# A change to a kernel

A Trainium2 kernel in Tile. Each change is traced through the code before it is run; then its result is given, and at the end why.

## The inputs

From the reference program:

~~~python
D_MODEL = 1024
BATCH = 1
SEQ = 256
DEPTH = 1
SB_HEADS = 8
SB_HEAD_DIM = 64
SB_WIDTH = SB_HEADS * SB_HEAD_DIM
SB_BLOCK = 128
GLA_HEADS = 4
GLA_DK = 64
GLA_DV = 128
GLA_KW = GLA_HEADS * GLA_DK
GLA_VW = GLA_HEADS * GLA_DV
GLA_RANK = 16
GLA_TAU = 16.0
GLA_CHUNK = 64
D_FF = 2816
CONV_WIDTH = 3
EPS = 1e-6
IN_SIZES = (SB_WIDTH, SB_WIDTH, SB_WIDTH,
            GLA_KW, GLA_KW, GLA_VW, GLA_VW,
            GLA_RANK,
            D_MODEL, D_MODEL)
IN_TOTAL = sum(IN_SIZES)
D_POOL = D_MODEL // 2
POOL_WINDOWS = (2, 4, 8, 16)
N_POOL_GROUPS = len(POOL_WINDOWS)
POOL_GROUP_DIM = D_POOL // N_POOL_GROUPS
V_HEAD_DIM = 64
N_HEADS = (D_MODEL // 2) // V_HEAD_DIM
D_ATTN = N_HEADS * V_HEAD_DIM
D_MIX = D_POOL + D_ATTN
QK_NOPE_DIM = 64
QK_ROPE_DIM = 32
QK_DIM = QK_NOPE_DIM + QK_ROPE_DIM
Q_LORA_RANK = D_MODEL // 4
KV_LORA_RANK = D_MODEL // 8
ROPE_THETA = 10000.0
Q_BLOCK = 128
D_IN_PROJ = D_POOL + Q_LORA_RANK + KV_LORA_RANK + QK_ROPE_DIM
N_EXPERTS = 32
def setup_inputs(seed=0):
    out = dict(first_inputs(seed))
    for name, value in second_inputs(seed + 1).items():
        if name != "x":
            out[name + "_2"] = value
    return out
def setup_inputs(seed=0):
    import zlib
    import numpy as np
    out = dict(_drawn_inputs(seed))
    spreads = {}
    factors = {'b_gate': 2.955, 'conv_b': 3.005, 'b_gate_up_2': 8.0, 'b_down_2': 8.0, 'b_router_2': 3.091}
    for name, (base, spread) in spreads.items():
        noise = np.random.default_rng([zlib.crc32(name.encode()), seed]).standard_normal(out[name].shape)
        drawn = base * np.exp(spread * noise) if base else spread * noise
        out[name] = __import__('jax').numpy.asarray(drawn.astype(out[name].dtype))
    for name, factor in factors.items():
        out[name] = (out[name] * factor).astype(out[name].dtype)
    return out
~~~

## The kernel

This version passes the check below. Parts that the changes do not touch are left out, as marked.

~~~python
from contextlib import ExitStack
import numpy as np
import concourse.bass as bass
import concourse.tile as tile
from concourse import mybir
F32 = mybir.dt.float32
F32R = mybir.dt.float32r
BF16 = mybir.dt.bfloat16
I32 = mybir.dt.int32
U32 = mybir.dt.uint32
AF = mybir.ActivationFunctionType
OP = mybir.AluOpType
AX = mybir.AxisListType
PSUM = bass.MemoryType.PSUM
PE = mybir.EngineType.PE
P = 128
T = 256
D = 1024
DC = 8
NF = 22
NE = 32
CAP = 64
EPS = 1e-6
NEG = -1.0e30
RING_A = 3
RING_B = 2
RING_X = 2
RING_C = 4
RING = RING_A + RING_B + RING_X + RING_C
HOT = 16
HOT_FROM = 4
HOT_TO = 30
QSCALE = 96.0 ** -0.5
ALPHA = 1.702
LIMIT = 7.0
VEC = {}
# ... lines 37 to 42 left out
NVEC = _n
CST = {}
# ... lines 45 to 49 left out
NCST = _n
# ... lines 51 to 63 left out
TWO_PI = 6.283185307179586
MAGIC = 12582912.0
PI_LO = 3.1415925
TWO_PI_PARTS = (6.28125, 0.0019350051879882812, 3.0199159795074593e-07)
W_IN_ORDER = (("gqk", 1536), ("gv", 2048), ("sbq", 0), ("sbk", 512), ("sbv", 1024), ("gr", 2560),
# ... lines 69 to 72 left out
    def put(name, v):
        (a, b), m = (CST[name], c) if name in CST else (CS1[name], c1)
        m[:, a:b] = v
    put("suf", np.where(i[:, None] >= i[None, :], -1.0, 0.0))
    same = (i[:, None] // 64) == (i[None, :] // 64)
# ... lines 78 to 155 left out
def build(nc, tc, a, out, dump=lambda name, ap: None, upto=99):
    ctx = ExitStack()
    mm = nc.tensor.matmul
    act = nc.scalar.activation
    vtt = nc.vector.tensor_tensor
    vts = nc.vector.tensor_scalar
    stt = nc.vector.scalar_tensor_tensor
    with ctx:
        enter = ctx.enter_context
        enter(tc.manual_schedule(engines={PE, mybir.EngineType.SP}))
        cp = enter(tc.tile_pool(name="cp", bufs=1))
        ring = [enter(tc.tile_pool(name="ra", bufs=RING_A))] * RING_A
        rx = enter(tc.tile_pool(name="rx", bufs=RING_X))
        aux = enter(tc.tile_pool(name="aux", bufs=4, space=PSUM))
        front = ExitStack()
        fenter = front.enter_context
        mmp = fenter(tc.tile_pool(name="mm", bufs=4, space=PSUM))
        hls = [fenter(tc.tile_pool(name="hl", side="right", bufs=2))] * 2
        fc = fenter(tc.tile_pool(name="fc", side="right", bufs=1))
        rs = fenter(tc.tile_pool(name="rs", side="right", bufs=1))
        phase = ExitStack()
        ctx.push(phase)
        def table(name, after=None):
            phase.close()
            with tc.issue_after(after.ins) if after else ExitStack():
                pre = tc.keep_in_program_order(nc.scalar.preload_act_table_set(name))
            phase.enter_context(tc.issue_after(pre.ins if hasattr(pre, "ins") else pre))
        LNEXP = "natural_log_exp_and_others"
        table(LNEXP)
        def load(pool, name, shape, ap, rows=P):
            t = pool.tile(shape, F32, name=name)
            nc.sync.dma_start(out=t if rows == P else t[0:rows, :], in_=ap)
            return t
        def ring_tile():
            ring.append(ring.pop(0))
            return ring[-1].tile([P, 4096], F32, name="w")
        def wload(ap, n=4096):
            t = ring_tile()
            nc.sync.dma_start(out=t[:, :n], in_=ap)
            return t
# ... lines 196 to 209 left out
        def bank(pool, name):
            return pool.tile([P, 512], F32, name=name)
        xs = ExitStack()
        hl0 = hls[0]
        hls.append(xs.enter_context(tc.tile_pool(name="hx", side="right", bufs=1)))
        def hl_tiles(shape, name=""):
            hls.append(hls.pop(0))
            return [hls[-1].tile(shape, F32R, name=name + n) for n in ("hi", "lo")]
        xhl = rx.tile([P, 4096], F32, name="w")
        halves = [xhl[:, i * 2048:(i + 1) * 2048].rearrange("p (k t) -> p k t", k=DC).bitcast(F32R) for i in range(2)]
        xsq = rx.tile([P, 4096], F32, name="w")
# ... lines 221 to 228 left out
        gf2 = load(cp, "gf2", [P, 2 * DC], a["gf2"])
        cst1 = load(fc, "cst1", [P, NCS1], a["cst1"])
        def vec(name, j=0, n=1):
            s = VEC[name][0]
            return vecs[:, s + j:s + j + n]
        def const(name):
            (s, e), t = (CST[name], cst) if name in CST else (CS1[name], cst1)
            return t[:, s:e]
        def const2(name):
            s, e = CS2[name]
            return cst2[:, s:e]
        ident = const2("ident")
        ones = cp.tile([P, P], F32, name="ones")
        nc.vector.memset(ones, 1.0)
        def rstd(ps, n, name, y=None):
            u = rs.tile([P, T], F32, name="rs_u")
            l = rs.tile([P, T], F32, name="rs_l")
            if y is None:
                y = rs.tile([P, T], F32, name=name)
# ... lines 248 to 255 left out
        def split(src, n, name=""):
            hi, lo = hl_tiles([P, n], name)
            act(hi, src, AF.Copy)
            vtt(lo, src, hi[:].bitcast(F32), op=OP.subtract)
            return hi, lo
        def split3(src, k, n):
            hi, lo = hl_tiles([P, 1024])
            hv = hi[:].rearrange("p (k n) -> p k n", k=k)
            lv = lo[:].rearrange("p (k n) -> p k n", k=k)
            act(hv, src, AF.Copy)
            vtt(lv, src, hv.bitcast(F32), op=OP.subtract)
            return hv, lv
        def unit_b(ps, hv, lv, xh, xl, nk, k0=0, k1=None, start=True):
            ks = range(k0, nk if k1 is None else k1)
            for k in ks:
                mm(ps, hv[:, k, :], xh[:, k, :], start=start and k == 0, stop=False, skip_group_check=True)
                mm(ps, hv[:, k, :], xl[:, k, :], start=False, stop=False, skip_group_check=True)
            for k in ks:
                mm(ps, lv[:, k, :], xh[:, k, :], start=False, stop=k == nk - 1, skip_group_check=True)
# ... lines 275 to 315 left out
        def run(gen):
            for _ in gen:
                pass
        def fill(gens, n):
            for _ in range(n):
                while gens:
                    try:
                        next(gens[0])
                        break
                    except StopIteration:
                        gens.pop(0)
        def colsum(sq, nk, ps, start=True, stop=True):
            for k in range(nk):
                mm(ps, ones, sq[:, k, :], start=start and k == 0, stop=stop and k == nk - 1, skip_group_check=True)
# ... lines 330 to 338 left out
        ap1 = ats.enter_context(tc.tile_pool(name="ap1", side="right", bufs=1))
        tp = ats.enter_context(tc.tile_pool(name="tp", side="right", bufs=2))
        cst = load(ap1, "cst", [P, NCST], a["cst"])
        nones = ap1.tile([P, P], F32R, name="nones")
        suf = ap1.tile([P, P], F32R, name="suf")
# ... lines 344 to 348 left out
        def s2():
            return ap1.tile([P, 512], F32, name="s2", bufs=3)
# ... lines 351 to 353 left out
        gqk = ap1.tile([P, 4, T], F32, name="gqk")
        gq, gk = gqk[:, 0:2, :], gqk[:, 2:4, :]
        vv = ap1.tile([P, 4, 512], F32, name="vv")
        gv, sbv = vv[:, 0:2, :], vv[:, 2:4, :]
        qk = ap1.tile([P, 8, T], F32, name="qk")
        sbq, sbk = qk[:, 0:4, :], qk[:, 4:8, :]
        gr = ap1.tile([P, 4, T], F32, name="gr")
        gates = ap1.tile([P, 16, T], F32, name="gates")
        r0 = rs.tile([P, T], F32, name="r")
        rcol = fc.tile([P, 2], F32, name="rcol")
        r0b = r0[:].unsqueeze(1).to_broadcast([P, 2, T])
        def ev_cols(dst, scale=None):
            def f(j, ps):
                o, i = dst[:, 2 * j:2 * j + 2, :], ps[:].rearrange("p (a t) -> p a t", a=2)
                if scale is None:
                    vtt(o, i, r0b, op=OP.mult)
                else:
                    stt(o, i, scale, r0b, op0=OP.mult, op1=OP.mult)
            return f
        def ev_gqk(j, ps):
            ev_cols((gq, gk)[j], (0.125, None)[j])(0, ps)
        def ev_rows(dst):
            def f(tt, ps):
                act(dst[:, tt, :], ps, AF.Copy, scale=rcol[:, tt:tt + 1])
            return f
        def later(f):
            yield from f()
# ... lines 381 to 388 left out
        wgs = tuple(ap1.tile([P, DC, 16], F32R, name=n) for n in ("wgh", "wgl"))
# ... lines 390 to 393 left out
        gaT = ap1.tile([16, T], F32, name="gaT")
        vtt(gaT, gaps[:16, :T], r0[0:16, :], op=OP.mult)
        rps = bank(aux, "aux")
        for tt in range(2):
# ... lines 398 to 412 left out
        for tt in range(2):
# ... lines 414 to 417 left out
        ls = ap1.tile([P, 2, 256], F32, name="ls")
# ... lines 419 to 429 left out
        cums = ap1.tile([P, 2, 4, 64], F32, name="ls")
# ... lines 431 to 433 left out
        qdki = ap1.tile([P, 4, T], F32, name="qdki")
        qd, ki = qdki[:, 0:2, :], qdki[:, 2:4, :]
        ke = ap1.tile([P, 2, T], F32, name="ke")
        fl = lambda t: (t if isinstance(t, bass.AP) else t[:]).rearrange("p k t -> p (k t)")
        dec = ap1.tile([P, 2, 4], F32, name="dec")
        act(e1, cumf, AF.Exp)
        vtt(fl(qd), fl(gq), e1, op=OP.mult)
        e2 = s2()
        act(e2, cumf, AF.Exp, scale=-1.0)
        vtt(fl(ki), fl(gk), e2, op=OP.mult)
# ... lines 444 to 448 left out
        vtt(fl(ke), fl(gk), e3, op=OP.mult)
        fill(fillers, 2)
        gm = ap1.tile([P, 1, 128], I32, name="gm")
        nc.vector.tensor_copy(gm[:, 0, :], const("glamask"))
        attT = ap1.tile([P, 2, 4, 128], F32, name="attT")
        nc.gpsimd.memset(attT, 0.0)
        kps = bank(aux, "aux")
        for tt in range(2):
# ... lines 457 to 467 left out
        ket = ap1.tile([P, 2, 2, 128], F32, name="ls")
# ... lines 469 to 484 left out
        S = ap1.tile([P, 3, 2, 128], F32, name="S")
# ... lines 486 to 504 left out
        og_s = ap1.tile([P, 2, 2, T], F32, name="gqk")
        gsq = ap1.tile([P, 2, 512], F32, name="attT")
# ... lines 507 to 514 left out
        gl = ap1.tile([P, 2, 512], F32, name="qdki")
# ... lines 516 to 521 left out
        bmask = ap1.tile([P, 128], BF16, name="bmask")
        nc.vector.tensor_copy(bmask, const("sbmask"))
        bid = fc.tile([P, 128], BF16, name="bid")
        nc.vector.tensor_copy(bid, ident)
        sh = ap1.tile([P, 4, T], F32R, name="sh")
        sl = ap1.tile([P, 4, T], F32R, name="sl")
        fill(fillers, 5)
        def sb_z(h):
# ... lines 530 to 537 left out
            l = tp.tile([P, 512], F32, name="t1")[:, :384]
            sp = tp.tile([P, 512], F32, name="t2")[:, :384]
# ... lines 540 to 543 left out
            parts = [ap1.tile([P, 384], F32R, name="sph", bufs=2), tp.tile([P, 512], F32R, name="t3")[:, :384]]
# ... lines 545 to 548 left out
        def sb_c(z, parts):
            for i, sp in enumerate(parts):
                mm(z[:, 0:256], suf, sp[:, 0:256], start=False, stop=False, skip_group_check=True)
                mm(z[:, 128:256], nones, sp[:, 256:384], start=False, stop=False, skip_group_check=True)
                mm(z[:, 256:384], suf, sp[:, 256:384], start=False, stop=i == 1, skip_group_check=True)
            w = tp.tile([P, 512], F32, name="t3")[:, :384]
            sb_step.append(act(w, z[:, :384], AF.Exp))
            return w
        def sb_o(h, w, ops):
            o = ops[(h % 2) * 64:(h % 2) * 64 + 64, 0:256]
            mm(o, sbv[:, 0, h * 64:(h + 1) * 64], w[:, 0:256], start=True, stop=False, skip_group_check=True)
            mm(o[:, 128:256], sbv[:, 1, h * 64:(h + 1) * 64], w[:, 256:384], start=False, stop=True,
               skip_group_check=True)
        def sb():
            for p in range(4):
                zz = [sb_z(2 * p + i) for i in range(2)]
                yield
                ww = [sb_c(*v) for v in zz]
                yield
                o = bank(mmp, "mm")
                for i in range(2):
                    sb_o(2 * p + i, ww[i], o)
                act(sh[:, p, :], o[:, :T], AF.Copy)
                vtt(sl[:, p, :], o[:, :T], sh[:, p, :].bitcast(F32), op=OP.subtract)
                yield
        gh = ap1.tile([P, 4, T], F32R, name="gqk")
        glo = ap1.tile([P, 4, T], F32R, name="attT")
        def gla_gate(h):
            sg = s2()[:, 0:T]
            act(sg, gr[:, h, :], AF.Exp, scale=-1.0)
            nc.gpsimd.tensor_scalar(sg, sg, 1.0, None, op0=OP.add)
            nc.vector.reciprocal(sg, sg)
            nc.gpsimd.tensor_tensor(gr[:, h, :], gr[:, h, :], sg, op=OP.mult)
            o = gl[:, h % 2, (h // 2) * 256:(h // 2 + 1) * 256]
            stt(o, o, vec("gla_norm", h), gr[:, h, :], op0=OP.mult, op1=OP.mult)
            act(gh[:, h, :], o, AF.Copy)
            vtt(glo[:, h, :], o, gh[:, h, :].bitcast(F32), op=OP.subtract)
# ... lines 586 to 597 left out
        def branch_split(c2):
            return [split3(v[:, :, c2 * 256:(c2 + 1) * 256], 4, 256) for v in wv[::-1]][::-1]
        first = branch_split(0)
        table("silu_and_others")
        posi = ap1.tile([P, T], I32, name="posi")
        nc.sync.dma_start(out=posi, in_=a["pos"].to_broadcast([P, T]))
        rope = const("rope")
        cs = fc.tile([P, T], F32, name="cs")
# ... lines 606 to 620 left out
        bg2 = fc.tile([P, 16], F32, name="bg2")
        vts(bg2, vec("b_gate", 0, 16), 0.5, None, op0=OP.mult)
        dump("ogla", gh.bitcast(F32))
        yh = ap1.tile([P, DC, T], F32R, name="vv")
        yl = ap1.tile([P, DC, T], F32R, name="qk")
        for c2 in range(4):
# ... lines 627 to 634 left out
            ya = tp.tile([P, 512], F32, name="t1")
            yb = tp.tile([P, 512], F32, name="t2")
# ... lines 637 to 647 left out
        xq = tp.tile([P, 2, T], F32, name="t1")
        def ev_out(t0):
            def f(j, ps):
# ... lines 651 to 653 left out
                q = tp.tile([P, 2, T], F32, name="t3")
# ... lines 655 to 670 left out
        def ffn_split(w, i, done=()):
            v = w[:].rearrange("p (k n) -> p k n", k=DC)
            return tuple(zip(*[*done, *[split3(v[:, :, (2 * i + s) * 128:(2 * i + s + 1) * 128], DC, 128)
                                        for s in range(len(done), 2)]]))
# ... lines 675 to 684 left out
        ring.extend([enter(tc.tile_pool(name="rb", side="left", bufs=RING_B))] * RING_B)
        tp = xs.enter_context(tc.tile_pool(name="fp", side="right", bufs=2))
        table("gelu_apprx_tanh_and_others")
        acc = [bank(aux, "aux") for _ in range(4)]
        apad = [tp.tile([P, T + 2], F32, name="apad%d" % i, bufs=1) for i in range(2)]
# ... lines 690 to 692 left out
        def ffn_pair(j, hv, lv):
# ... lines 694 to 698 left out
            g = tp.tile([P, T], F32, name="ffg")
            vtt(g, ps[:, T:2 * T], rf, op=OP.mult)
            b = tp.tile([P, T], F32, name="ffb")
# ... lines 702 to 706 left out
            hi = tp.tile([P, T], F32R, name="ffh", bufs=4)
            lo = tp.tile([P, T], F32R, name="ffl", bufs=4)
# ... lines 709 to 711 left out
        def ffn_out(k, hv, lv, cs=range(8), first=False, last=False):
            hi, lo = actq[k]
            for c in cs:
                o = acc[c // 2][:, (c % 2) * T:(c % 2 + 1) * T]
                w1 = hv[:, c * 128:(c + 1) * 128]
                w2 = lv[:, c * 128:(c + 1) * 128]
                mm(o, w1, hi, start=first and c % 2 == 0, stop=False, skip_group_check=True)
                mm(o, w1, lo, start=False, stop=False, skip_group_check=True)
                mm(o, w2, hi, start=False, stop=last, skip_group_check=True)
# ... lines 721 to 745 left out
        bX = enter(tc.tile_pool(name="bX", side="left", bufs=1))
        bx = ExitStack()
        b2x = bx.enter_context(tc.tile_pool(name="b2x", side="left", bufs=1))
        X = bX.tile([P, DC, T], F32, name="X")
        vh = b2x.tile([P, DC, T], F32R, name="vh")
        vl = b2x.tile([P, DC, T], F32R, name="vl")
        gfa = fc.tile([P, DC], F32, name="gfa")
# ... lines 753 to 761 left out
        for c2 in range(4):
            q = tp.tile([P, 2, 2, T], F32, name="nsq", bufs=2)
# ... lines 764 to 767 left out
            for i in range(2):
                q_ = tp.tile([P, T], F32, name=("ffh", "ffl")[i], bufs=4)
                vtt(q_, q[:, i, 0, :], q[:, i, 1, :], op=OP.add)
                sums.append(q_)
        y12 = b2x.tile([P, 2, T], F32, name="y12")
        r1, r12 = y12[:, 0, :], y12[:, 1, :]
        r12b = r12.unsqueeze(1).to_broadcast([P, 2, T])
        def norms():
# ... lines 776 to 779 left out
            u12 = tp.tile([P, 2, T], F32, name="u12", bufs=1)
            l12 = tp.tile([P, 2, T], F32, name="l12", bufs=1)
# ... lines 782 to 794 left out
        def ev_qkv(j, ps):
            if j == 0:
                vtt(qkv["qkl"][:, 0:2, :], ps[:].rearrange("p (a t) -> p a t", a=2), r12b, op=OP.mult)
            else:
                vtt(qkv["qkl"][:, 2, :], ps[:, 0:T], r12, op=OP.mult)
                vtt(qkv["kr"], ps[0:64, T:2 * T], r12[0:64, :], op=OP.mult)
# ... lines 801 to 807 left out
        b2 = front.enter_context(tc.tile_pool(name="b2", side="right", bufs=1))
        b3x = ExitStack()
        b3 = b3x.enter_context(tc.tile_pool(name="b3", side="right", bufs=1))
# ... lines 811 to 817 left out
        qkl = qkv["qkl"] = b3.tile([P, 3, T], F32, name="qkl")
        krd = b3.tile([P, T], F32, name="kr")
        kr = qkv["kr"] = krd[0:64, :]
        run(head)
        upad = b2.tile([P, 4, T + 16], F32, name="pa")
        nc.gpsimd.memset(upad[:, :, 0:16], 0.0)
        def ev_u(j, ps):
            vtt(upad[:, 2 * j:2 * j + 2, 16:], ps[:].rearrange("p (a t) -> p a t", a=2), r12b, op=OP.mult)
        ufill = [tile_b(w2s[1], DC, vh, vl, ev_u)]
        fill(ufill, 1)
        q2 = b3.tile([P, 3, T], F32, name="diff")
# ... lines 829 to 832 left out
        ra = rb = b3.tile([P, 2, T], F32, name="pt")
# ... lines 834 to 851 left out
        q4 = b2x.tile([P, 8, T], F32, name="vh")
        k4 = b2x.tile([P, 8, T], F32, name="vl")
        for i in range(2):
            nc.vector.tensor_copy(k4[64:128, 4 * i:4 * i + 4, :], krd[64:128, :].unsqueeze(1).to_broadcast([64, 4, T]))
        V = b3.tile([P, 2, 512], F32, name="V")
# ... lines 857 to 874 left out
        for tt in range(2):
# ... lines 876 to 878 left out
        sA = b2.tile([P, 4, T + 16], F32, name="pb")
        sB = b3.tile([P, 4, T + 16], F32, name="pc")
        W = T + 16
# ... lines 882 to 886 left out
        tmp = b3.tile([P, 4, 16], F32, name="ptmp")
        diff = b3.tile([P, 4, T], F32, name="diff")
        yp = b3.tile([P, 4, T], F32, name="pc")
# ... lines 890 to 895 left out
        q3 = b2.tile([P, 4, T], F32, name="pb")
        mh = b2.tile([P, DC, T], F32R, name="wq")
        ml = [b2.tile([P, 4, T], F32R, name=n) for n in ("wkv", "pa")]
# ... lines 899 to 920 left out
        bmla = b3.tile([P, 128], BF16, name="bmla")
        nc.vector.tensor_copy(bmla, const("mlamask"))
        prt = {}
        def mla_s(h):
# ... lines 925 to 929 left out
            mx = b3.tile([P, 2], F32, name="mx", bufs=3)
# ... lines 931 to 933 left out
            if h % 2 == 0:
                prt[0] = b3.tile([P, 2, 384], F32, name=("qkl", "diff")[(h // 2) % 2])
            pr = prt[0][:, h % 2, :]
            sm = b3.tile([P, 2], F32, name="sm", bufs=3)
# ... lines 938 to 943 left out
        def mla_t(h, pr):
            ps = bank(mmp, "mm")
            for i in range(3):
                nc.tensor.transpose(ps[:, i * 128:(i + 1) * 128], pr[:, i * 128:(i + 1) * 128], ident)
            pt = b3.tile([P, 384], F32, name=("pt", "wpool")[h % 2])
            nc.scalar.copy(pt, ps[:, 0:384])
            return pt
        def mla_o(p, pts):
            ops = bank(mmp, "mm")
            for st_ in range(2):
                for i in range(2):
                    h = 2 * p + i
                    o = ops[i * 64:i * 64 + 64, 128 * st_:256]
                    mm(o, V[:, st_, h * 64:(h + 1) * 64], pts[i][:, 256 * st_:256 + 128 * st_], start=st_ == 0,
                       stop=st_ == 1, skip_group_check=True)
            act(q3[:, p, :], ops[:, 0:T], AF.Square)
            act(mh[:, 4 + p, :], ops[:, 0:T], AF.Copy, scale=vec("out_attn", p))
            stt(ml[1][:, p, :], ops[:, 0:T], vec("out_attn", p), mh[:, 4 + p, :].bitcast(F32),
                op0=OP.mult, op1=OP.subtract)
        prs_done = [False]
        def heads():
            prs, pts = {}, {}
            for i in range(8 + 4):
# ... lines 967 to 970 left out
                if 0 <= i - 2 < 8:
                    pts[i - 2] = mla_t(i - 2, prs.pop(i - 2))
                    yield
                if i >= 4 and i % 2 == 0:
                    mla_o((i - 4) // 2, [pts.pop(i - 4), pts.pop(i - 3)])
                    yield
        yb = [[bank(aux, "aux") for _ in range(2)] for _ in range(2)]
        def out_part(half, ys, first):
            for k in range(4):
                kc = 4 * half + k
                hi, lo = split(wo2[half][:, k * 1024:(k + 1) * 1024], 1024)
                for tt in range(2):
                    s_ = slice(tt * 128, (tt + 1) * 128)
                    for nh in range(2):
                        n_ = slice(nh * 512, (nh + 1) * 512)
                        for part in range(3):
                            mm(ys[tt][nh], ml[half][:, k, s_] if part == 1 else mh[:, kc, s_], (hi, hi, lo)[part][:, n_],
                               start=first and k == 0 and part == 0, stop=k == 3 and part == 2, skip_group_check=True)
                    yield
        def residual():
            for tt in range(2):
                for c in range(DC):
                    mm(yb[tt][c // 4][:, (c % 4) * 128:(c % 4 + 1) * 128], X[:, c, tt * 128:(tt + 1) * 128], ident,
                       start=c % 4 == 0, stop=False, skip_group_check=True)
                yield
# ... lines 996 to 1000 left out
        for step, _ in enumerate(hd):
# ... lines 1002 to 1006 left out
            if prs_done[0] and len(wexp) < RING - RING_C - 1:
                bx.close()
                ring[:0] = [enter(tc.tile_pool(name="rc", side="left", bufs=1))]
                wexp.append(eload(len(wexp)))
            if step >= 14:
                fill(outp, 1)
        b3x.close()
        ring[:0] = [enter(tc.tile_pool(name="re", side="left", bufs=1))]
        wexp.append(eload(len(wexp)))
        fill(outp, 99)
        wexp.append(eload(len(wexp)))
        x2m = bX.tile([P, 2, D], F32, name="X")
        x2 = x2m
        for tt in range(2):
            for nh in range(2):
                nc.scalar.copy(x2[:, tt, nh * 512:(nh + 1) * 512], yb[tt][nh])
        ya = [[bank(aux, "aux") for _ in range(2)] for _ in range(2)]
        op1 = out_part(1, ya, True)
# ... lines 1025 to 1027 left out
        for tt in range(2):
# ... lines 1029 to 1032 left out
        rt_ = b2.tile([P, 2], F32, name="rt_")
        ssq = bX.tile([P, 2, 2], F32, name="ssq")
# ... lines 1035 to 1037 left out
        for tt in range(2):
            for nh in range(2):
                n_ = slice(nh * 512, (nh + 1) * 512)
                stt(x2m[:, tt, n_], ya[tt][nh], rt_[:, tt:tt + 1], x2[:, tt, n_], op0=OP.mult, op1=OP.add)
                act(q3[:, 2 * tt:2 * tt + 2, :].rearrange("p a t -> p (a t)"), x2m[:, tt, n_], AF.Square,
                    accum_out=ssq[:, tt, nh:nh + 1])
        dump("x2", x2m)
        front.close()
        ring[:0] = [enter(tc.tile_pool(name="rd", side="left", bufs=RING_C - 2))] * (RING_C - 2)
        mo = enter(tc.tile_pool(name="mo", side="right", bufs=1))
        rt = ExitStack()
        rp = rt.enter_context(tc.tile_pool(name="rp", side="right", bufs=1))
        pgu = enter(tc.tile_pool(name="pgu", bufs=1, space=PSUM))
        pg = enter(tc.tile_pool(name="pg", bufs=2, space=PSUM))
        while len(wexp) < RING - 2:
            wexp.append(eload(len(wexp)))
        bgs = load(rp, "bgs", [P, 1024], a["bgu"])
        while len(wexp) < RING:
            wexp.append(eload(len(wexp)))
        rm, tr_u, tr_l = (mo.tile([P, 2], F32, name=n) for n in ("rm", "tr_u", "tr_l"))
        vtt(tr_u, ssq[:, :, 0], ssq[:, :, 1], op=OP.add)
        vts(tr_u, tr_u, 1.0 / D, EPS, op0=OP.mult, op1=OP.add)
        act(tr_l, tr_u, AF.Ln)
        act(rm, tr_l, AF.Exp, scale=-0.5)
        vtt(tr_l, rm, rm, op=OP.mult)
        vtt(tr_l, tr_l, tr_u, op=OP.mult)
        vts(tr_l, tr_l, -0.5, 1.5, op0=OP.mult, op1=OP.add)
        vtt(rm, rm, tr_l, op=OP.mult)
        hT = mo.tile([P, 2, DC, 128], F32, name="xl")
        banks = [bank(pg, "tr"), bank(pg, "tr"), bank(pgu, "g"), bank(pgu, "u")]
        for tt in range(2):
            for nh in range(2):
                ps = banks[2 * tt + nh]
                for j in range(4):
                    nc.tensor.transpose(ps[:, j * 128:(j + 1) * 128],
                                        x2m[:, tt, nh * 512 + j * 128:nh * 512 + (j + 1) * 128], ident)
                o = hT[:, tt, 4 * nh:4 * nh + 4, :].rearrange("p a b -> p (a b)")
                (nc.scalar.copy if nh == 0 else nc.vector.tensor_copy)(o, ps)
        y = [[bank(aux, "aux") for _ in range(2)] for _ in range(2)]
        def y_init(tt, nh):
            mm(y[tt][nh], ident, x2m[:, tt, nh * 512:(nh + 1) * 512], start=True, stop=False, skip_group_check=True)
        lt = bank(pg, "tr")
        for tt in range(2):
            for c in range(DC):
                q = 32 * (c % 4)
                mm(lt[q:q + 32, tt * 128:(tt + 1) * 128], wr[:, c, :], hT[:, tt, c, :], start=c < 4, stop=c >= 4,
                   skip_group_check=True)
        lts = rp.tile([P, T], F32, name="lts")
        nc.vector.tensor_copy(lts, lt[:, 0:T])
        y_init(0, 0)
        lps = bank(pg, "tr")
        for tt in range(2):
            mm(lps[:, tt * NE:(tt + 1) * NE], lts[:, tt * 128:(tt + 1) * 128], const2("sel"), start=True, stop=True)
        y_init(0, 1)
        lg = rp.tile([P, 2, NE], F32, name="lg")
        mx = rp.tile([P, 2, 8], F32, name="rmx")
        ix = rp.tile([P, 2, 8], U32, name="rix")
        ixf = rp.tile([P, 2, 4], F32, name="rixf")
        g4 = rp.tile([P, 2, 4], F32, name="g4")
        gs = rp.tile([P, 2], F32, name="gs")
        for tt in range(2):
            stt(lg[:, tt, :], lps[:, tt * NE:(tt + 1) * NE], rm[:, tt:tt + 1], br, op0=OP.mult, op1=OP.add)
            nc.vector.max(mx[:, tt, :], lg[:, tt, :])
            nc.vector.max_index(ix[:, tt, :], mx[:, tt, :], lg[:, tt, :])
        dump("lg", lg)
        nc.vector.tensor_copy(ixf, ix[:, :, 0:4])
        oh = rp.tile([P, 8, NE], F32, name="roh")
        og = rp.tile([P, 8, NE], F32, name="rog")
        flat8 = lambda t: t[:].rearrange("p a b -> p (a b)").unsqueeze(2).to_broadcast([P, 8, NE])
        vtt(oh, const2("iota32").unsqueeze(1).to_broadcast([P, 8, NE]), flat8(ixf), op=OP.is_equal)
        M = rp.tile([P, 2, NE], F32, name="M")
        G = mo.tile([P, 2, NE], F32, name="G")
        nc.vector.tensor_reduce(M, oh[:].rearrange("p (t k) e -> p t e k", t=2), axis=AX.X, op=OP.add)
        xn = [mo.tile([P, 2, D], F32R, name=n) for n in ("xh", "xl")]
        for tt in range(2):
            act(xn[0][:, tt, :], x2m[:, tt, :], AF.Copy, scale=rm[:, tt:tt + 1])
        ps = bank(pgu, "g")
        uex = const2("uex")
        mm(ps[:, 0:64], uex, M[:].rearrange("p a e -> p (a e)"), start=True, stop=False, skip_group_check=True)
        mm(ps[:, 32:64], ones, M[:, 0, :], start=False, stop=True, skip_group_check=True)
        y_init(1, 0)
        y_init(1, 1)
        tot = bank(pgu, "u")
        for tt in range(2):
            mm(tot[:, 0:32], ones, M[:, tt, :], start=tt == 0, stop=tt == 1)
        pos = mo.tile([P, 2, NE], F32, name="pos1")
        stt(pos[:].rearrange("p a e -> p (a e)"), ps[:, 0:64], 1.0, M[:].rearrange("p a e -> p (a e)"),
            op0=OP.add, op1=OP.mult)
        iota = const2("iota")
        def onehots(es, scale, name, block=0, pool=None, ts=nc.gpsimd.tensor_scalar, pos=None):
            pos = placed if pos is None else pos
            t = (pool or wk).tile([P, 2, len(es) * CAP], F32 if scale else F32R, name=name)
            for i, e in enumerate(es):
                for tt in range(2):
                    o, r = t[:, tt, i * CAP:(i + 1) * CAP], iota[:, block * CAP:(block + 1) * CAP]
                    if scale:
                        ts(o, r, pos[:, tt, e:e + 1], scale(e, tt), op0=OP.is_equal, op1=OP.mult)
                    else:
                        made[0] = ts(o, r, pos[:, tt, e:e + 1], None, op0=OP.is_equal)
            return t
        def gcol(e, tt):
            return placed[:, 5 + tt, e:e + 1]
        def gcol_own(e, tt):
            return G[:, tt, e:e + 1]
        made = [None]
        first_oh = onehots([0, 1], None, "oh", pool=mo, ts=vts, pos=pos)
        room_x = bX.tile([P, 2 * D], F32, name="X")
        rooms = {"xg": room_x[:, 0:D], "ds": room_x[:, D:2 * D]}
        xg = rooms["xg"].rearrange("p (k n) -> p k n", k=DC)
        rest_of = ExitStack()
        rest_of.enter_context(tc.issue_after(made[0].ins))
        for tt in range(2):
            stt(xn[1][:, tt, :], x2m[:, tt, :], rm[:, tt:tt + 1], xn[0][:, tt, :].bitcast(F32), op0=OP.mult, op1=OP.subtract)
        first_ps = [bank(pg, "tr") for _ in range(2)]
        for part in range(2):
            for b in range(2):
                for j in range(4):
                    c = b * 4 + j
                    for tt in range(2):
                        mm(first_ps[b][:, j * 128:(j + 1) * 128], xn[part][:, tt, c * 128:(c + 1) * 128],
                           first_oh[:, tt, :], start=part == 0 and j == 0 and tt == 0,
                           stop=part == 1 and j == 3 and tt == 1, skip_group_check=True)
                if part:
                    cs_ = slice(b * 4, b * 4 + 4)
                    evac1 = vtt(xg[:, cs_, :], first_ps[b][:].rearrange("p (a b) -> p a b", a=4),
                                gf2[:, cs_].unsqueeze(2).to_broadcast([P, 4, 128]), op=OP.mult)
        rest_of.close()
        bgu = mo.tile([P, 2, 512], F32R, name="bgu")
        bgf = bgu[:].rearrange("p a n -> p (a n)")
        act(bgf, bgs, AF.Copy)
        rest_of.enter_context(tc.issue_after(evac1.ins))
        nc.gpsimd.tensor_tensor(bgf[64:128, :], bgs[64:128, :], bgf[64:128, :].bitcast(F32), op=OP.subtract)
        for tt in range(2):
            vts(g4[:, tt, :], mx[:, tt, 0:4], mx[:, tt, 0:1], None, op0=OP.subtract)
            act(g4[:, tt, :], g4[:, tt, :], AF.Exp, accum_out=gs[:, tt:tt + 1])
        nc.vector.reciprocal(gs, gs)
        vtt(g4, g4, gs[:].unsqueeze(2).to_broadcast([P, 2, 4]), op=OP.mult)
        vtt(og, oh, flat8(g4), op=OP.mult)
        nc.vector.tensor_reduce(G, og[:].rearrange("p (t k) e -> p t e k", t=2), axis=AX.X, op=OP.add)
        cnt = rp.tile([P, NE], F32, name="cnt")
        cm = rp.tile([P, 8], F32, name="cm")
        ci = rp.tile([P, 8], U32, name="ci")
        cif = rp.tile([P, 1], F32, name="cif")
        em = rp.tile([P, 1, NE], F32, name="em")
        emi = rp.tile([P, 1, NE], I32, name="emi")
        stt(cnt, tot[:, 0:32], 1.0, const2("swap"), op0=OP.add, op1=OP.mult)
        nc.vector.max(cm, cnt)
        nc.vector.max_index(ci, cm, cnt)
        nc.vector.tensor_copy(cif, ci[:, 0:1])
        vts(em[:, 0, :], const2("iota32"), cif[:, 0:1], None, op0=OP.is_equal)
        nc.vector.tensor_copy(emi, em)
        tabx = rp.tile([P, 1024], F32, name="bgs")
        tab, tabm = (tabx[:, i * 512:i * 512 + 7 * NE].rearrange("p (a e) -> p a e", e=NE) for i in range(2))
        nc.gpsimd.tensor_copy(tab[:, 0:2, :], pos)
        nc.gpsimd.tensor_copy(tab[:, 2:4, :], const2("selb").rearrange("p (a e) -> p a e", a=2))
        nc.gpsimd.tensor_copy(tab[:, 4, :], const2("iota32"))
        nc.gpsimd.tensor_copy(tab[:, 5:7, :], G)
        tabs = rp.tile([P, 7], F32, name="tabs")
        placed = mo.tile([P, 7, NE], F32, name="placed")
        nc.vector.tensor_copy(placed, tab)
        vtt(tabm, tab, em[:].to_broadcast([P, 7, NE]), op=OP.mult)
        nc.vector.tensor_reduce(tabs, tabm, axis=AX.X, op=OP.add)
        nc.vector.copy_predicated(placed, emi[:].to_broadcast([P, 7, NE]), tab[:, :, HOT:HOT + 1].to_broadcast([P, 7, NE]))
        nc.vector.tensor_copy(placed[:, :, HOT], tabs)
        selb = mo.tile([P, 2, NE], F32R, name="selb")
        nc.vector.tensor_copy(selb, placed[:, 2:4, :])
        idp = mo.tile([1, NE], I32, name="idp")
        nc.vector.tensor_copy(idp, placed[0:1, 4, :])
        who_at.append(idp)
        cf = rp.tile([1, 3, NE], F32, name="cf")
        over = rp.tile([1, 8], F32, name="over")
        word = mo.tile([1, 8], I32, name="word")
        for b in range(3):
            stt(cf[:, b, :], tot[0:1, 0:32], float((b + 1) * CAP), const2("pow2")[0:1, :], op0=OP.is_gt, op1=OP.mult)
        vtt(em[0:1, 0, :], em[0:1, 0, :], cf[:, 0, :], op=OP.mult)
        vtt(cf[:, 0, :], cf[:, 0, :], em[0:1, 0, :], op=OP.subtract)
        nc.vector.tensor_reduce(over[:, 0:6], cf[:].rearrange("p b (h e) -> p (b h) e", h=2), axis=AX.X, op=OP.add)
        nc.vector.tensor_reduce(over[:, 6:7], over[:, 0:6], axis=AX.X, op=OP.add)
        nc.vector.tensor_copy(over[:, 7:8], over[:, 6:7])
        nc.vector.tensor_copy(word, over)
        rest_of.close()
        rt.close()
        wk = enter(tc.tile_pool(name="wk", side="right", bufs=1))
        def gather(xg, oh, n, part):
            per = 512 // n
            ps = bank(pg, "tr")
            for j in range(per):
                c = part * per + j
                for i in range(4):
                    mm(ps[:, j * n:(j + 1) * n], xn[i // 2][:, i % 2, c * 128:(c + 1) * 128], oh[:, i % 2, :],
                       start=i == 0, stop=i == 3)
            cs_ = slice(part * per, (part + 1) * per)
            vtt(xg[:, cs_, :], ps[:].rearrange("p (a b) -> p a b", a=per),
                gf2[:, cs_].unsqueeze(2).to_broadcast([P, per, n]), op=OP.mult)
        def scatter(og, ot):
            ops = bank(pg, "tr")
            for tt in range(2):
                nc.tensor.transpose(ops[:, tt * 128:(tt + 1) * 128], og[:, tt, :], ident)
            nc.scalar.copy(ot, ops[:, 0:T])
        def picked(sel):
            t = wk.tile([P, 2 * CAP], F32R, name="pick", bufs=2)
            nc.gpsimd.tensor_copy(t[:].rearrange("p (a n) -> p a n", a=2), sel.to_broadcast([P, 2, CAP]))
            return t
        def hidden(e, xg, wg, wu, um, late=False, own=False):
            gu = [bank(pgu, "g"), bank(pgu, "u")]
            pick = picked(const2("selb").rearrange("p (a e) -> p a e", a=2)[:, :, e:e + 1] if own or late else selb[:, :, e:e + 1])
            for i, ws in enumerate((wg, wu)):
                if not late:
                    mm(gu[i], pick, bgu[:, i, :], start=True, stop=False, skip_group_check=True)
                for k in range(DC):
                    if late and k == DC - 1:
                        mm(gu[i], pick, bgu[:, i, :], start=False, stop=False, skip_group_check=True)
                    for hf in range(2):
                        mm(gu[i][hf * 64:hf * 64 + 64, :], xg[:, k, :],
                           ws[k // 4][:, (k % 4) * D + hf * 512:(k % 4) * D + (hf + 1) * 512],
                           start=late and k == 0, stop=k == DC - 1, skip_group_check=True)
                t = wk.tile([P, 512], F32, name="sg")
                if i == 0:
# ... lines 1256 to 1261 left out
        def turn(um, at=None):
            ps = bank(pg, "tr")
            for j in range(4):
                nc.tensor.transpose(ps[:, j * 128:(j + 1) * 128], um[:, j * 128:(j + 1) * 128], ident)
            if at is None:
                at = wk.tile([P, 4, 2, CAP], F32, name="sg")
            nc.scalar.copy(at[:], ps[:].rearrange("p (a b c) -> p a b c", a=4, b=2))
            return at
        def down(at, wd):
            ps = bank(pg, "tr")
            for k in range(DC):
                for dh in range(2):
                    mm(ps[dh * 64:dh * 64 + 64, :], at[:, k % 4, k // 4, :],
                       wd[k // 4][:, (k % 4) * D + dh * 512:(k % 4) * D + (dh + 1) * 512],
                       start=k == 0, stop=k == DC - 1, skip_group_check=True)
            return ps
        def down_half(at, wdh):
            ps = bank(pg, "tr")
            for k in range(DC):
                for c in range(2):
                    mm(ps[c * 64:c * 64 + 64, 0:256], at[:, k % 4, k // 4, :],
                       wdh[:, k * 512 + c * 256:k * 512 + (c + 1) * 256], start=k == 0, stop=k == DC - 1,
                       skip_group_check=True)
            return ps
        def over_if(e, block):
            w = words[2 * (block - 1) + e // 16]
            return tc.If(((w >> (e % 16)) & 1) > 0, preferred_fallthrough_block=False)
        def over_hidden(e, wg, wu, room, block, own=False):
            xg_ = room[:, 0:512].rearrange("p (k n) -> p k n", k=DC)
            gather(xg_, onehots([e], None, "oh1", block, pos=pos if own else None), CAP, 0)
            hidden(e, xg_, wg, wu, room[:, 512:1024], own=own)
        def over_down(e, wd, room, block, own=False):
            ot_, um_ = room[:, 0:T], room[:, 512:1024]
            scatter(onehots([e, e], gcol_own if own else gcol, "og", block, pos=pos if own else None), ot_)
            at_ = turn(um_)
            if e == NE - 1:
                for dh in range(2):
                    ps = down_half(at_, wd[dh])
                    for c in range(2):
                        nc.scalar.copy(um_[0:64, c * 256:(c + 1) * 256], ps[c * 64:c * 64 + 64, 0:256])
                    for tt in range(2):
                        mm(y[tt][dh], ot_[0:64, tt * 128:(tt + 1) * 128], um_[0:64, :], start=False, stop=False,
                           skip_group_check=True)
                return
            nc.scalar.copy(um_, down(at_, wd))
            for tt in range(2):
                for dh in range(2):
                    r_ = slice(dh * 64, dh * 64 + 64)
                    mm(y[tt][dh], ot_[r_, tt * 128:(tt + 1) * 128], um_[r_, :], start=False, stop=False,
                       skip_group_check=True)
        def over_rest(e, wx, room, block):
            with over_if(e, block):
                for i in range(4):
                    nc.scalar.dma_start(out=wx[i], in_=a["wexp"][e, i])
                over_hidden(e, wx[0:2], wx[2:4], room, block, own=True)
                for i in range(2):
                    nc.scalar.dma_start(out=wx[i], in_=a["wexp"][e, 4 + i])
                over_down(e, wx[0:2], room, block, own=True)
        def combine(ot, ds, tt, rows=slice(0, 128), halves=(0, 1)):
            for dh in halves:
                mm(y[tt][dh], ot[rows, tt * 128:(tt + 1) * 128], ds[rows, dh * 512:(dh + 1) * 512], start=False,
                   stop=False, skip_group_check=True)
        def xg_tile():
            return rooms["xg"].rearrange("p (k n) -> p k n", k=DC)
        def ot_tile():
            return wk.tile([P, T], F32, name="ot", bufs=2)
# ... lines 1328 to 1332 left out
        LAST = 6 * NE - 8
        for e in range(NE - 2):
# ... lines 1335 to 1338 left out
            um = wk.tile([P, 512], F32, name="um")
            if odd:
                oh = onehots([e + 1, e + 2], None, "oh", pool=mo)
            hidden(e, xg[:, :, odd * CAP:(odd + 1) * CAP], wg, wu, um,
                   late=e == 0)
            if e == 0:
                ps = bank(pg, "tr")
                for tt in range(2):
                    nc.tensor.transpose(ps[0:NE, tt * 128:(tt + 1) * 128], G[:, tt, :], ident)
# ... lines 1348 to 1389 left out
        um = wk.tile([P, 512], F32, name="um")
# ... lines 1391 to 1401 left out
        um = wk.tile([P, 512], F32, name="um")
# ... lines 1403 to 1420 left out
        ss = mo.tile([P, 2, 2], F32, name="ss")
        junk = wk.tile([P, 512], F32, name="um")
# ... lines 1423 to 1428 left out
        for tt in range(2):
# ... lines 1430 to 1432 left out
        for tt in range(2):
            combine(ot, ds, tt, halves=(1,))
        u, b, r, l = (mo.tile([P, 2], F32, name=n) for n in ("fin_u", "fin_b", "fin_r", "fin_l"))
        vts(b, ss[:, :, 0], 1.0 / D, EPS, op0=OP.mult, op1=OP.add)
        for tt in range(2):
# ... lines 1438 to 1446 left out
        for tt in range(2):
# ... lines 1448 to 1451 left out
def kernel(**inputs):
    import concourse.bacc as _bacc
    from concourse.bass_utils import run_bass_kernel_spmd as _run
    nc = _bacc.Bacc("TRN2", target_bir_lowering=False, num_devices=1, dynamic_dma_scratch_size=1024)
    arrays = layout(inputs)
    a = {k: nc.dram_tensor("in_" + k, v.shape, mybir.dt.from_np(v.dtype), kind="ExternalInput").ap()
         for k, v in arrays.items()}
    out = nc.dram_tensor("out_0", (1, T, D), F32, kind="ExternalOutput").ap()
    with tile.TileContext(nc) as tc:
        build(nc, tc, a, out)
    r = _run(nc, [{"in_" + k: v for k, v in arrays.items()}], core_ids=[0])
    return r.results[0]["out_0"]
~~~

## The check

Each version is built for the chip and then run in the instruction-level simulator with its race detector on. The run must end, and the outputs must be finite and agree with the reference within bounds. A version can fail by a data race, a semaphore race, a deadlock, NaN or inf, wrong values, a read of memory that it has not written, or a refusal by the build. The simulator fills memory that was never written with NaN and refuses most reads of bytes that still belong to an earlier tile. Tile gives a tile its slot at its first write; tiles of one tag take their slots in the order in which the code first writes them, while other ready work may be reordered; a deadlock over slots is found when the kernel is built. The race detector takes semaphore waits and drains, with what follows from them, as order. Queue order serves between TensorE's matmuls and transposes, except in the row-tile case below; on another engine it does not order a compute instruction's write after an earlier compute instruction's read, whatever the distance. It also counts as data races, when nothing orders them, two engines on one PSUM bank and 32-partition quadrant, reads included; two matmuls from different row tiles of one tiling mode into one bank and quadrant; and two Pool instructions in which different Q7 cores both read or both write the same 16 partitions, the cores being counted from each operand's start partition. A wait on an engine's compute instruction covers its earlier compute instructions. Most reads of SBUF or PSUM bytes last written under another tensor's name are refused, padding included.

## Change 1, to the kernel above

~~~diff
--- before.py
+++ after.py
@@ -1084,10 +1084,10 @@
                    skip_group_check=True)
         lts = rp.tile([P, T], F32, name="lts")
         nc.vector.tensor_copy(lts, lt[:, 0:T])
+        lps = bank(pg, "tr")
+        for tt in range(2):
+            mm(lps[:, tt * NE:(tt + 1) * NE], lts[:, tt * 128:(tt + 1) * 128], const2("sel"), start=True, stop=True)
         y_init(0, 0)
-        lps = bank(pg, "tr")
-        for tt in range(2):
-            mm(lps[:, tt * NE:(tt + 1) * NE], lts[:, tt * 128:(tt + 1) * 128], const2("sel"), start=True, stop=True)
         y_init(0, 1)
         lg = rp.tile([P, 2, NE], F32, name="lg")
         mx = rp.tile([P, 2, 8], F32, name="rmx")
@@ -1145,28 +1145,40 @@
         rooms = {"xg": room_x[:, 0:D], "ds": room_x[:, D:2 * D]}
         xg = rooms["xg"].rearrange("p (k n) -> p k n", k=DC)
         rest_of = ExitStack()
-        rest_of.enter_context(tc.issue_after(made[0].ins))
-        for tt in range(2):
-            stt(xn[1][:, tt, :], x2m[:, tt, :], rm[:, tt:tt + 1], xn[0][:, tt, :].bitcast(F32), op0=OP.mult, op1=OP.subtract)
+        after = made[0].ins
         first_ps = [bank(pg, "tr") for _ in range(2)]
-        for part in range(2):
-            for b in range(2):
-                for j in range(4):
-                    c = b * 4 + j
-                    for tt in range(2):
-                        mm(first_ps[b][:, j * 128:(j + 1) * 128], xn[part][:, tt, c * 128:(c + 1) * 128],
-                           first_oh[:, tt, :], start=part == 0 and j == 0 and tt == 0,
-                           stop=part == 1 and j == 3 and tt == 1, skip_group_check=True)
-                if part:
-                    cs_ = slice(b * 4, b * 4 + 4)
-                    evac1 = vtt(xg[:, cs_, :], first_ps[b][:].rearrange("p (a b) -> p a b", a=4),
-                                gf2[:, cs_].unsqueeze(2).to_broadcast([P, 4, 128]), op=OP.mult)
-        rest_of.close()
+        def rows_lo(tt, b):
+            c_ = slice(b * 512, (b + 1) * 512)
+            with tc.issue_after(after):
+                return stt(xn[1][:, tt, c_], x2m[:, tt, c_], rm[:, tt:tt + 1], xn[0][:, tt, c_].bitcast(F32),
+                           op0=OP.mult, op1=OP.subtract)
+        def first_gather(part, tt, b):
+            for j in range(4):
+                c = b * 4 + j
+                mm(first_ps[b][:, j * 128:(j + 1) * 128], xn[part][:, tt, c * 128:(c + 1) * 128], first_oh[:, tt, :],
+                   start=part == 0 and j == 0 and tt == 0, stop=part == 1 and j == 3 and tt == 1, skip_group_check=True)
+        def first_evac(b):
+            cs_ = slice(b * 4, b * 4 + 4)
+            with tc.issue_after(after):
+                return vtt(xg[:, cs_, :], first_ps[b][:].rearrange("p (a b) -> p a b", a=4),
+                           gf2[:, cs_].unsqueeze(2).to_broadcast([P, 4, 128]), op=OP.mult)
+        for b in range(2):
+            for tt in range(2):
+                first_gather(0, tt, b)
+        for tt in range(2):
+            after = rows_lo(tt, 0).ins
+            first_gather(1, tt, 0)
+        after = rows_lo(0, 1).ins
+        after = first_evac(0).ins
+        after = rows_lo(1, 1).ins
+        for tt in range(2):
+            first_gather(1, tt, 1)
+        evac1 = first_evac(1)
         bgu = mo.tile([P, 2, 512], F32R, name="bgu")
         bgf = bgu[:].rearrange("p a n -> p (a n)")
         act(bgf, bgs, AF.Copy)
         rest_of.enter_context(tc.issue_after(evac1.ins))
-        nc.gpsimd.tensor_tensor(bgf[64:128, :], bgs[64:128, :], bgf[64:128, :].bitcast(F32), op=OP.subtract)
+        vtt(bgf[64:128, :], bgs[64:128, :], bgf[64:128, :].bitcast(F32), op=OP.subtract)
         for tt in range(2):
             vts(g4[:, tt, :], mx[:, tt, 0:4], mx[:, tt, 0:1], None, op0=OP.subtract)
             act(g4[:, tt, :], g4[:, tt, :], AF.Exp, accum_out=gs[:, tt:tt + 1])
@@ -1188,10 +1200,10 @@
         nc.vector.tensor_copy(emi, em)
         tabx = rp.tile([P, 1024], F32, name="bgs")
         tab, tabm = (tabx[:, i * 512:i * 512 + 7 * NE].rearrange("p (a e) -> p a e", e=NE) for i in range(2))
-        nc.gpsimd.tensor_copy(tab[:, 0:2, :], pos)
-        nc.gpsimd.tensor_copy(tab[:, 2:4, :], const2("selb").rearrange("p (a e) -> p a e", a=2))
-        nc.gpsimd.tensor_copy(tab[:, 4, :], const2("iota32"))
-        nc.gpsimd.tensor_copy(tab[:, 5:7, :], G)
+        nc.scalar.copy(tab[:, 0:2, :], pos)
+        nc.scalar.copy(tab[:, 2:4, :], const2("selb").rearrange("p (a e) -> p a e", a=2))
+        nc.scalar.copy(tab[:, 4, :], const2("iota32"))
+        nc.scalar.copy(tab[:, 5:7, :], G)
         tabs = rp.tile([P, 7], F32, name="tabs")
         placed = mo.tile([P, 7, NE], F32, name="placed")
         nc.vector.tensor_copy(placed, tab)
~~~

### Trace

1. The hunks, in order.
   - Hunk 1: `lps = bank(pg, "tr")` and its two matmuls move ahead of `y_init(0, 0)`. It touches a `tr` bank of `pg` and the `aux` bank `y[0][0]`.
   - Hunk 2a: the two whole-row `stt` writes of `xn[1]` become four half-row writes, `rows_lo(tt, b)`, of 512 columns each. It touches `xn[1]` (mo tag `xl`), `x2m` (bX tag `X`) and `rm`.
   - Hunk 2b: the gather loop becomes `first_gather(part, tt, b)` over the banks `first_ps[0]` and `first_ps[1]`.
   - Hunk 2c: evacuation becomes `first_evac(b)`, writing `xg`, a view of `room_x` (bX tag `X`). Each Vector instruction gets an `issue_after` edge to the `after` current at that call.
   - Hunk 2d: the `bgf[64:128, :]` subtraction moves from Pool to Vector.
   - Hunk 3: four Pool copies into `tab` (rp tag `bgs`) become ScalarE copies.

2. Hunk 1. PE is under `manual_schedule`, so its order is as written. The `tr` tag has 2 slots. Its first writes run banks[0], banks[1], `lt`, `lps`, first_ps[0], first_ps[1], and that order does not change. `lps` needs banks[1] evacuated by its copy into `hT`, and needs `lts`, which is copied before it. Neither depends on `y_init(0, 0)`. The `aux` order among the `y` tiles stays (0,0), (0,1), (1,0), (1,1). Nothing breaks here.

3. Hunk 2b, accumulation flags. Does any matmul add onto stale bits? For b=0 the order is part 0, tt=0, j=0..3, then tt=1, j=0..3. Only j=0, tt=0 has `start`, which clears the bits of the whole 2 KiB bank for all four quadrants. Then j=1..3 at tt=0 find clear bits and overwrite, and tt=1 adds. Part 1 with tt=0 and tt=1 adds twice more per column block, and `stop` falls on part 1, j=3, tt=1. For b=1 the same holds in the other bank. The Trainium skill states this rule: without `first_mm`, a matmul overwrites where the bit is clear and adds where it is set. Each block gets its four terms.

4. Hunk 2a, written before read. `first_gather(1, 0, 0)` reads `xn[1][:, 0, 0:512]`, which `rows_lo(0, 0)` writes just before. `first_gather(1, 1, 0)` reads the tt=1 half after `rows_lo(1, 0)`. The b=1 gathers read columns 512 to 1023 after `rows_lo(0, 1)` and `rows_lo(1, 1)`. The `xl` slot formerly belonged to `hT`, whose last readers are the `lt` matmuls, issued earlier on PE. All bytes are written under the new name.

5. Hunk 2c, bank conflict. `first_evac(0)` reads first_ps[0] while PE may write first_ps[1]. These are two tiles and so two banks, and the last matmul into bank 0 is an ordinary dependency of the evacuation. There is no shared bank × quadrant.

6. Hunk 2c, the destination. Which slot does `xg` occupy? The lines are `bX = enter(tc.tile_pool(name="bX", side="left", bufs=1))`, `X = bX.tile([P, DC, T], F32, name="X")`, `x2m = bX.tile([P, 2, D], F32, name="X")` and `room_x = bX.tile([P, 2 * D], F32, name="X")`. All three are 8192 bytes per partition, in one tag with one slot. So `room_x` takes the slot that `x2m` holds, at its own first write, and only once every accessor of `x2m` has released it.

7. What is the first write of `room_x`? `xg` is `rooms["xg"]` = `room_x[:, 0:D]` rearranged. No line between the tile() call and the gathers writes `room_x`, so it is `first_evac(0)`, with b=0 writing `xg[:, 0:4, :]`.

8. Which `x2m` readers come before that write, and which after? Walking the Vector order by hand:
   - `after` = made[0]: `rows_lo(0, 0)` reads `x2m[:, 0, 0:512]`.
   - `rows_lo(1, 0)` reads `x2m[:, 1, 0:512]`.
   - `rows_lo(0, 1)` reads `x2m[:, 0, 512:1024]`.
   - `after = first_evac(0).ins`: first write of `room_x`.
   - `after = rows_lo(1, 1).ins`: reads `x2m[:, 1, 512:1024]`.
   
   In the old text both `stt` reads stood before the whole gather, so the last read of `x2m` preceded the first write of `room_x`. Now one read follows it.

9. Could the scheduler move `rows_lo(1, 1)` ahead of `first_evac(0)`? Vector is not in the `manual_schedule` set, so ready work there may be reordered. But `rows_lo` traces its `stt` inside `with tc.issue_after(after)`. `after` is a variable of `build` read at call time, and at that call it holds `first_evac(0).ins`. Both instructions are on Vector, so the edge applies: `rows_lo(1, 1)` must be queued behind `first_evac(0)`.

10. The circle then closes. `first_evac(0)` needs the slot of tag `X`; the slot needs the release of `x2m`; that release depends on all accessors, `rows_lo(1, 1)` included; `rows_lo(1, 1)` needs `first_evac(0)` issued. With `bufs=1` there is no second slot. Is it possible that the tag is not the name? Other pairs, such as `q4 = b2x.tile(..., name="vh")` after `vh`, and `ring_tile` with `name="w"`, use the name as the slot key across different variables. The cycle stands.

11. Hunk 2d. `bgf[64:128, :]` and `bgs[64:128, :]` both start at partition 64, so the two SBUF inputs share a quadrant. Output and second input coincide exactly, and `tensor_tensor` has no 2-port mode, so the in-place form is sound. The edge to `evac1` adds only order.

12. Hunk 3. `tabx` shares tag `bgs` with the loaded `bgs`; its first write, now on ScalarE, waits for `act(bgf, bgs, AF.Copy)` and the Vector subtraction, both traced earlier. The operands `pos`, `selb`, `iota32` and `G` are in SBUF, legal for ScalarE, with `G` written by `tensor_reduce` before. No cycle arises from it.

13. Weighing. Hunks 1, 2b, 2d and 3 hold. The interleaving of `first_evac(0)` before `rows_lo(1, 1)` makes the one-slot tag `X` wait on a reader that is forced behind the waiter. This does not depend on timing and would be met while the kernel is scheduled, before any simulated run. The forecast is a deadlock over slots found by the build.

Verdict before the run: it deadlocks (chance of passing: 4 in 100).

### Result

The version deadlocked.

~~~text
DeadlockException: Deadlock detected!
Tile bgs_5533 (needed by I-5535, InstTensorCopy from kernel.py::1204) is waiting for a slot of tag 'bgs' (without tag= or offset=, a tile's tag is its name) of pool 'rp' (bufs=1); all of that tag's slots are held by bgs_5361.
Tile X_5469 (needed by I-5499, InstTensorTensor from kernel.py::1163) is waiting for a slot of tag 'X' (without tag= or offset=, a tile's tag is its name) of pool 'bX' (bufs=1); all of that tag's slots are held by X_5244.
If the tiles on a line above must be live at the same time, raise bufs= for their tag or give some of them another tag.
  line 1472, in kernel: with tile.TileContext(nc) as tc:
~~~

## Trying a fix

Step 10 found this fault: X_5469, needed by I-5499 at line 1163, is `room_x`, and X_5244 is `x2m`. The line for bgs_5533 follows, since bgs_5361 waits on the subtraction behind `evac1`. The last `x2m` read must be queued before `first_evac(0)`.

~~~diff
--- before.py
+++ after.py
@@ -1170,6 +1170,6 @@
             first_gather(1, tt, 0)
         after = rows_lo(0, 1).ins
+        after = rows_lo(1, 1).ins
         after = first_evac(0).ins
-        after = rows_lo(1, 1).ins
         for tt in range(2):
             first_gather(1, tt, 1)
~~~

All four `rows_lo` reads of `x2m` now precede `first_evac(0)`, and the earlier `y_init` matmuls read it before the gathers, so tag `X` can be released. Then `evac1` and the Vector subtraction can run and free `bgs`. No tile or byte is added. The remaining risk is a hidden race or a later slot cycle around the ScalarE table copies; the operands traced show neither, so passing is likely. Chance of passing: 91 in 100.

The patched version passed the check.

The run confirms that the new order builds and passes the check; the patched version was not run on a chip. The patch cures the fault for the check. It gives up only the placing of `first_evac(0)` ahead of `rows_lo(1, 1)`; the half-row splits and the rest of the change stay. A tag of its own for `room_x` would also break the cycle, but it costs 8192 more bytes per partition, and the pools open at the router leave no such room in the 224 KiB; this was not tried. No hunk was tested alone.

## Why change 1 failed

The rule that decides the case is given with the check: Tile gives a tile its slot at its first write. With one slot for tag `X`, every read of `x2m` must therefore be free to go before the first write of `room_x`. In the first kernel both `stt` reads preceded the evacuations, and that order protected these lines.

On a chip. The build stops while the instructions are being ordered, so no program exists and nothing reaches a chip.

The trace in hindsight. Steps 6 to 10 decided it and hold. The doubt in step 10, whether the name is the tag, is settled by the message. Step 12 found no cycle arising from the `bgs` tag; the message lists `bgs` as blocked too, but only downstream of `X`, and the patched version keeps those copies on ScalarE. Step 8's list of `x2m` readers covers only those on Vector near the gathers; the `y_init` and `xn[0]` reads stand earlier in the code and do not alter the result.

To carry over. When a change adds or moves ordering edges, check whether an instruction that others are queued behind is the first write of a tile whose tag has no free slot. Every access to the old tile whose slot it needs must be free to go before that write.
